# A change to a kernel

A Trainium2 kernel in raw Bass. Each change is traced through the code before it is run; then its result is given, and at the end why.

## The inputs

From the reference program:

~~~python
D_MODEL = 1024
BATCH = 1
SEQ = 512
DEPTH = 2
GRID_W = 64
CTX_LEN = 256
HEAD_DIM = 64
A_HEADS = 8
A_KV_HEADS = 2
B_HEADS = 8
Q_BLOCK = 128
NA_ROWS_MAX = 8
NA_COLS = 16
ROPE_THETA = 10000.0
GLA_HEADS = 4
GLA_DK = D_MODEL // 2
GLA_DV = D_MODEL
GLA_GATE_RANK = 16
GLA_GATE_NORM = 16.0
GLA_CHUNK = 64
N_EXPERTS = 16
EC_CAPACITY = 2
EXPERT_FF = 1024
N_EVEN = (DEPTH + 1) // 2
N_ODD = DEPTH // 2
ATTN_SIZES = (A_HEADS * HEAD_DIM, A_KV_HEADS * HEAD_DIM, A_KV_HEADS * HEAD_DIM, B_HEADS * HEAD_DIM, B_HEADS * HEAD_DIM, B_HEADS * HEAD_DIM)
ATTN_HEADS = (A_HEADS, A_KV_HEADS, A_KV_HEADS, B_HEADS, B_HEADS, B_HEADS)
ATTN_IN = A_HEADS * HEAD_DIM + 2 * A_KV_HEADS * HEAD_DIM + 3 * B_HEADS * HEAD_DIM
ATTN_MIX = (A_HEADS + B_HEADS) * HEAD_DIM
GLA_SIZES = (GLA_DK, GLA_DK, GLA_DV, GLA_DV, GLA_GATE_RANK, GLA_GATE_RANK)
GLA_IN = 2 * GLA_DK + 2 * GLA_DV + 2 * GLA_GATE_RANK
EPS = 1e-6
kernel_name = 'hybrid_gqa_natten_gla_ecmoe_prefix'
~~~

The reference program's inputs, by name, type and shape:

~~~text
x: float32 [1, 512, 1024]
c: float32 [1, 1024]
ctx: float32 [1, 256, 1024]
c_ctx: float32 [1024]
ada_w: float32 [2, 1024, 6144]
ada_b: float32 [2, 6144]
norm1_g: float32 [2, 1024]
norm2_g: float32 [2, 1024]
attn_w_in: float32 [1, 1024, 2304]
attn_w_out: float32 [1, 1024, 1024]
a_q_norm: float32 [1, 64]
a_k_norm: float32 [1, 64]
b_q_norm: float32 [1, 64]
b_k_norm: float32 [1, 64]
na_rpb: float32 [1, 8, 15, 31]
gla_w_in: float32 [1, 1024, 3104]
gla_gk_w_f: float32 [1, 16, 512]
gla_gk_b_f: float32 [1, 512]
gla_gk_w_b: float32 [1, 16, 512]
gla_gk_b_b: float32 [1, 512]
gla_o_norm: float32 [1, 256]
gla_w_out: float32 [1, 1024, 1024]
moe_router: float32 [2, 1024, 16]
moe_w_gate: float32 [2, 16, 1024, 1024]
moe_w_up: float32 [2, 16, 1024, 1024]
moe_w_down: float32 [2, 16, 1024, 1024]
~~~

## The kernel

This version passes the check below. Parts that the changes do not touch are left out, as marked.

~~~python
from collections import namedtuple
from contextlib import ExitStack
# ... lines 3 to 8 stand in the diff
ALU = mybir.AluOpType
ACT = mybir.ActivationFunctionType
X_AXIS = mybir.AxisListType.X
def named(**things):
    return namedtuple("Named", list(things))(**things)
P = 128
D = 1024
KD = D // P
LAT, CTX = 512, 256
TOK = LAT + CTX
LT, CT = LAT // P, CTX // P
TT = LT + CT
# ... lines 21 to 25 left out
E = 16
FF = 1024
CAP_L, CAP_C = 2 * LAT // E, 2 * CTX // E
G_H, G_DK, G_DV, CHUNK = 4, 128, 256, 64
EPS = 1e-6
MASKED = -1e30
BW = 512
SLOTS = 6
# ... lines 34 to 38 left out
def shape_constants():
# ... lines 40 to 57 left out
    out[:, C_FLIP:] = np.kron(np.eye(2), np.eye(GRID_W)[::-1])
    return out
def build(nc, A, out, stop=None):
    ctx = ExitStack()
    with ctx:
        def sb(name, shape, dt=F32):
            return ctx.enter_context(nc.sbuf_tensor(name, shape, dt))
# ... lines 65 to 71 stand in the diff
        SC = sb("SC", [P, KD, 2])
        SCT = sb("SCT", [P, 2, KD, 2])
        MCOL = sb("MCOL", [P, 2, 48, 2])
        ACOL = sb("ACOL", [P, 2, 2, KD, 2])
        MROW = sb("MROW", [P, 2, D])
        GA = sb("GA", [P, 2, HD])
        GB = sb("GB", [P, 2])
        RW = sb("RW", [P, 2, KD, E])
        ONORM = sb("ONORM", [P, G_DV])
# ... lines 81 to 97 stand in the diff
        ACC = [nc.dram_tensor(f"moe_sum_{l}", ((TOK, LAT)[l], D), F32, kind="Internal").ap() for l in range(2)]
        ACT_CONSTS, POOL_CONSTS = 16 * 4, 16 * 16
        passed = sem("passed")
        plan = [(("ada", 0, c), c) for c in range(4)]
# ... lines 102 to 108 left out
        place, filled = {}, [0] * SLOTS
# ... lines 110 to 112 left out
        slot_full = [sem(f"slot_full{s}") for s in range(SLOTS)]
        slot_free = [sem(f"slot_free{s}") for s in range(SLOTS)]
        consts_loaded, small_loaded = sem("consts_loaded"), sem("small_loaded")
        engine_done = {k: sem(f"phase_done_{k}") for k in ("pe", "dve", "act", "pool")}
        def slot(name, k=KD):
            return RING[:, place[name][0], :].rearrange("p (k n) -> p k n", k=k)
# ... lines 119 to 127 stand in the diff
            return slot_free[place[name][0]]
        def begin(eng, me, n):
            for k, s in engine_done.items():
                if k != me:
                    eng.wait_ge(s, n)
        def end(eng, me):
            eng.drain().then_inc(engine_done[me], 1)
# ... lines 135 to 144 left out
        def dve_after(ins):
            steps["dve"] += 1
            ins.then_inc(dve_step, 1)
            nc.vector.wait_ge(dve_step, steps["dve"])
# ... lines 149 to 152 left out
        def pool_after(ins):
            steps["pool"] += 1
            ins.then_inc(pool_step, 1)
            nc.gpsimd.wait_ge(pool_step, steps["pool"])
        def group(tag, *names):
            return named(**{n: sem(f"{n}_{tag}") for n in names})
        def uses(sems, counts):
            sems = sems._asdict()
            out, before = [], {k: 0 for k in sems}
            for c in counts:
                out.append(named(**sems, n=named(**before)))
                before = {k: before[k] + c[k] for k in before}
            return out
# ... lines 166 to 170 left out
        prj = group("prj", "product", "squares", "inverse", "rstd", "v_out", "scaled", "stage",
                    "turned", "evac")
        att = group("att", "scores", "biased", "negmax", "probs", "normal", "turned", "evac_act",
                    "evac_dve", "mixed", "evac_mix")
        outp = uses(group("out", "gate_turned", "gate_act", "product", "added"),
# ... lines 176 to 186 stand in the diff
        mg = group("mg", "squares", "inverse", "rstd", "scaled", "turned", "evac")
        block = ctx.enter_context(nc.Block())
        wout_a2 = sem("wout_a2")
        wz_loaded = sem("wz_loaded")
        acc_cleared = [sem(f"moe_sum_cleared{l}") for l in range(2)]
# ... lines 192 to 197 stand in the diff
        ada_at |= {(2, 2 * i + 1): [x] for i, x in enumerate(ada_steps(0, (2, 3, 4, 5)))}
        ada_at |= {(3, 5 * i + 3): [x] for i, x in enumerate(ada_steps(1, range(6)))}
        ADA_ROWS = XR[0:2, 7800:8824]
        V = xr(0, TT, (A_KV + B_H) * HD)
        QK_A = RING[:, 2, 0:5 * TOK].rearrange("p (j t) -> p j t", j=5)
        QK_B = RING[:, 3:5, :].rearrange("p s n -> p (s n)")[:, 0:8 * TOK].rearrange("p (j t) -> p j t", j=8)
# ... lines 204 to 227 left out
        gates = [(d, j) for d in range(2) for j in range(G_H)]
# ... lines 229 to 248 left out
        def _(sp):
            sp.dma_start(H[:, 0:LT, :], A["x"][0].rearrange("(t p) d -> p t d", p=P)).then_inc(h_loaded, 16)
            def load(name, src, dst=None):
                s, n = place[name]
                if n:
                    sp.wait_ge(slot_free[s], n)
                sp.dma_start(slot(name) if dst is None else dst, src).then_inc(slot_full[s], 16)
            def load_ada(l, c):
                load(("ada", l, c), A["ada_w"][l].rearrange("(p k) n -> p k n", p=P)[:, :, c * BW:(c + 1) * BW])
            def after_phase(n):
                for done in engine_done.values():
                    sp.wait_ge(done, n)
            def load_experts(l, ready):
                w3 = [A[w][l].rearrange("e (p k) n -> p e k n", p=P)
                      for w in ("moe_w_gate", "moe_w_up", "moe_w_down")]
                def half_matrix(s, e):
                    return w3[s // 2][:, bass.ds(e, 1) if not isinstance(e, int) else slice(e, e + 1),
                                      4 * (s % 2):4 * (s % 2) + 4, :].rearrange("p e k n -> p (e k) n")
                for s, wait in ready:
# ... lines 268 to 278 stand in the diff
                     slot(("win", c))[:, :, 0:hi - lo])
            for c in range(2):
                load_ada(0, c)
            sp.dma_start(H[:, LT:TT, :], A["ctx"][0].rearrange("(t p) d -> p t d", p=P)).then_inc(h_loaded, 16)
# ... lines 283 to 292 left out
            sp.wait_ge(bias_copied, 48)
# ... lines 294 to 301 left out
            sp.wait_ge(att.scores, N_A)
# ... lines 303 to 311 left out
            load_experts(0, [(s, {0: lambda: sp.wait_ge(att.biased, B_H * LT),
# ... lines 313 to 323 left out
            sp.dma_start(out.rearrange("(t p) d -> p t d", p=P), H[:, 0:LT, :]).then_inc(out_stored, 16)
            sp.wait_ge(out_stored, 16)
        @block.tensor
        def _(pe):
            mm = nc.tensor.matmul
            def ada(where):
                for what, l, i in ada_at.get(where, ()):
                    if what == "chunk":
# ... lines 332 to 340 left out
                        last.then_inc(ada_s.product, 1)
# ... lines 342 to 376 left out
            def out_projection(l, tiles, MIXT):
# ... lines 378 to 383 left out
                for t in range(tiles):
                    if t >= 2:
                        pe.wait_ge(s.added, s.n.added + t - 1)
# ... lines 387 to 391 left out
                    last.then_inc(s.product, 1)
                pe.drain().then_inc(free(("wout", l, 0)), 1)
                pe.drain().then_inc(free(("wout", l, 1)), 1)
            def route(l, tiles):
# ... lines 396 to 403 left out
                n = NSLOT[l]
                for i in range(2):
                    last = nc.tensor.transpose(bank(4)[0:n, 128 + i * E:128 + (i + 1) * E],
                                               STAT[0:E, 96 + i * 96:96 + i * 96 + n], ident[0:E, 0:E])
# ... lines 408 to 456 stand in the diff
            for i in range(6):
                ada((0, i))
            end(pe, "pe")
            begin(pe, "pe", 1)
# ... lines 461 to 476 left out
            for u, (c, t) in enumerate(units):
# ... lines 478 to 486 left out
                last.then_inc(prj.product, 1)
# ... lines 488 to 494 left out
            def attend(first, N):
                for i in range(first, N + 3):
                    if i < N:
# ... lines 498 to 505 left out
                        mm(bank(b0 + 1)[:, 0:CTX], q, key[:, LAT:TOK], start=True, stop=True).then_inc(att.scores, 1)
# ... lines 507 to 675 left out
        def _(dve):
            v = nc.vector
            def ada(where):
                for what, l, i in ada_at.get(where, ()):
                    if what == "turn":
                        dve.wait_ge(ada_s.turned, 6 * l + i + 1)
                        v.tensor_tensor(MCOL[:, l, i * KD:(i + 1) * KD, :],
                                        bank(7)[:, 0:16].rearrange("p (k w) -> p k w", w=2),
                                        VCOL[:, l, i * KD:(i + 1) * KD].unsqueeze(2).to_broadcast([P, KD, 2]),
                                        ALU.add).then_inc(ada_s.cols, 1)
                        if i in (1, 4):
                            dve.wait_ge(ada_s.cols, 6 * l + i + 1)
                            at = 48 + KD * (i // 3)
# ... lines 689 to 691 left out
            def norm(l, w, tiles):
# ... lines 693 to 695 left out
                v.reciprocal(STAT[:, 8:8 + tiles], MSR[:, 0:tiles]).then_inc(s.inverse, 1)
                dve.wait_ge(s.rstd, s.n.rstd + 1)
                for t in range(tiles + 1):
                    if t < tiles:
                        v.tensor_scalar(xhat[:, t, :], H[:, t, :], MSR[:, t:t + 1], None, ALU.mult).then_inc(s.xhat, 1)
# ... lines 701 to 710 left out
            def residual(l, tiles):
# ... lines 712 to 716 left out
                for t in range(tiles):
                    dve.wait_ge(s.product, s.n.product + t + 1)
# ... lines 719 to 721 left out
                    v.engine_nop().then_inc(s.added, 1)
            def route(l, tiles):
# ... lines 724 to 732 left out
                v.tensor_tensor(lg[:, 0:tiles], ps, small[:, 0:tiles].unsqueeze(2).to_broadcast([P, tiles, E]),
                                ALU.subtract).then_inc(s.shifted, 1)
# ... lines 735 to 741 left out
                v.engine_nop().then_inc(s.aff, 1)
# ... lines 743 to 754 left out
                if tiles > LT:
                    dve_after(v.tensor_scalar(pack[:, CAP_L:96], idx[32:48, 0:CAP_C], float(LAT), None, ALU.add))
                    dve_after(v.tensor_copy(pack[:, 96 + CAP_L:192], work[32:48, 0:CAP_C]))
                v.engine_nop().then_inc(s.packed, 1)
                dve.wait_ge(s.routed, s.n.routed + 1)
                n = NSLOT[l]
                dve_after(v.memset(IDXT[:, :], 0))
                dve_after(v.tensor_copy(IDXT[0:n, 0:E], bank(4)[0:n, 128:128 + E]))
# ... lines 763 to 795 stand in the diff
                    dve.wait_ge((s.readback0, s.readback1)[t % 2], s.n.readback0 + 16 * (t // 2 + 1))
                    b = buf[:, t % 2, :]
                    dve_after(v.tensor_tensor(b, b, MROW[:, 0 if t < LT else 1, :], ALU.mult))
                    v.tensor_tensor(H[:, t, :], H[:, t, :], b, ALU.add).then_inc(s.added, 1)
# ... lines 800 to 803 left out
            v.tensor_tensor(SC[:, :, :], SCT[:, 0], cv, ALU.mult).then_inc(cond_ready, 1)
# ... lines 805 to 815 left out
            for u, (c, t) in enumerate([(c, t) for c in range(5) for t in range(TT)]):
                if c == 4:
                    dve.wait_ge(prj.product, u + 1)
                    v.engine_nop().then_inc(prj.scaled, 1)
# ... lines 820 to 867 left out
                v.engine_nop().then_inc(prj.stage, 1)
# ... lines 869 to 871 left out
            def softmax(first, N):
                nbias = 0
                for i in range(first, N + 3):
                    if i < N:
# ... lines 876 to 879 left out
                        if u.biased:
                            nbias += 1
                            lo = (u.head * NSH + (ROWS - 2 - 2 * u.t)) * GRID_W
                            v.tensor_tensor(bank(b0), bank(b0), BIAS[:, lo:lo + LAT], ALU.add).then_inc(att.biased, 1)
# ... lines 884 to 950 left out
            for h in range(G_H):
                for d in range(2):
# ... lines 953 to 963 left out
                    for eo in range(2):
                        sl = slice(eo * CHUNK, (eo + 1) * CHUNK)
                        last = v.tensor_tensor(qz4[:, :, eo, sl], q4[:, :, sl], e4[:, :, sl], ALU.mult)
                        dve_after(last)
                    v.engine_nop().then_inc(gs.qdec, 1)
# ... lines 969 to 972 left out
                    v.tensor_tensor(L.TMP[:, LAT:TOK], cum[:, cx:cx + 1].to_broadcast([P, CTX]), cum[:, LAT:TOK],
                                    ALU.subtract).then_inc(gs.diff, 1)
                    dve.wait_ge(gs.e_neg, n + 1)
                    v.tensor_tensor(L.KI, L.KI, GK[:, h, 0:LAT], ALU.mult).then_inc(gs.kinv, 1)
                    dve.wait_ge(gs.e_diff, n + 1)
                    v.tensor_tensor(L.KS, L.TMP, GK[:, h, :], ALU.mult).then_inc(gs.kst, 1)
                for d in range(2):
# ... lines 980 to 988 left out
                    v.engine_nop().then_inc(gs.a_out, 1)
                for i in range(2 * LT):
                    for d in range(2):
                        L = lanes[d]
                        if i < 2 * LT - 1:
# ... lines 994 to 999 left out
                            v.scalar_tensor_tensor(out=L.S[:, (i + 1) % 2, :], in0=L.S[:, i % 2, :],
                                                   scalar=L.DEC[:, c:c + 1], in1=bank(4 * d + 2)[:, 256:512],
                                                   op0=ALU.mult, op1=ALU.add).then_inc(gs.state, 1)
                        if i % 2:
# ... lines 1004 to 1008 left out
                            first = (i < LT)
                            if first:
                                v.tensor_copy(o, ob).then_inc(gs.o_out, 1)
                            else:
                                dve.wait_ge(gs.o_out, k - 1)
                                v.tensor_tensor(o, o, ob, ALU.add).then_inc(gs.o_out, 1)
# ... lines 1015 to 1021 left out
            for t in range(LT):
# ... lines 1023 to 1025 left out
                v.tensor_tensor(GO[:, t, :], GO[:, t, :], OG[:, t, :], ALU.mult).then_inc(mg.scaled, 1)
# ... lines 1027 to 1038 left out
        def _(act):
            a = nc.scalar.activation
            def ada(where):
                for what, l, i in ada_at.get(where, ()):
                    if what == "chunk":
                        act.wait_ge(ada_s.product, 12 * l + i + 1)
                        if i % 2 == 0 and (l, i) != (0, 0):
                            act.wait_ge(ada_s.turned, 6 * l + i // 2)
                        a(ADA_ROWS[:, (i % 2) * BW:(i % 2 + 1) * BW], bank(7)[0:2, :], ACT.Copy).then_inc(ada_s.rows, 1)
            def norm(l, w, tiles):
# ... lines 1049 to 1053 left out
                a(MSR[:, 0:tiles], STAT[:, 8:8 + tiles], ACT.Sqrt).then_inc(s.rstd, 1)
                for u in range(tiles):
                    act.wait_ge(s.turned, s.n.turned + u + 1)
                    st = 0 if u < LT else 1
                    for k in range(4):
                        last = a(UT[:, k, u * P:(u + 1) * P], bank(2 * (u % 2))[:, k * P:(k + 1) * P], ACT.Identity,
                                 bias=MCOL[:, l, 3 * w * KD + k, st:st + 1], scale=ACOL[:, l, w, k, st:st + 1])
# ... lines 1061 to 1089 stand in the diff
                    eng.dma_start(VCOL[:, l, at:at + KD * n].rearrange("p (v k) -> p v k", k=KD),
                                  src.rearrange("(v p k) -> p v k", p=P, k=KD)).then_inc(
                                      vec_loaded if at >= 64 else consts_loaded, 16)
            vectors(act, 0, ((64, A["c"][0]), (72, A["c_ctx"])))
# ... lines 1094 to 1121 left out
            for u, (c, t) in enumerate(act_units):
                b = bank(u % 4)
                act.wait_ge(prj.product, u + 1)
# ... lines 1125 to 1128 left out
                if c == 1:
                    a(V[:, t, 0:P], b[:, P:2 * P], ACT.Copy).then_inc(prj.v_out, 1)
                elif c == 3:
                    a(V[:, t, P:P + 256], b[:, 256:512], ACT.Copy).then_inc(prj.v_out, 1)
                elif c == 4:
                    a(V[:, t, P + 256:P + 512], b[:, 0:256], ACT.Copy).then_inc(prj.v_out, 1)
# ... lines 1135 to 1145 left out
            def exponentials(first, N):
                for i in range(first, N + 3):
# ... lines 1148 to 1157 left out
                    if first <= j < N:
# ... lines 1159 to 1161 left out
                        if heads[j].t < LT:
                            a(PROBT[:, j % 2, 0:LAT], bank(4), ACT.Copy).then_inc(att.evac_act, 1)
# ... lines 1164 to 1166 left out
                    if first <= j < N:
                        u = heads[j]
                        act.wait_ge(att.mixed, j + 1)
                        a(UT[u.base:u.base + HD, u.mix, u.t * P:(u.t + 1) * P], bank(6)[u.base:u.base + HD, 0:P],
                          ACT.Copy).then_inc(att.evac_mix, 1)
            exponentials(0, N_A)
            for i in range(1, BIAS_N, 2):
                act.wait_ge(bias_flipped, i + 1)
                a(BIAS[:, i * BW:(i + 1) * BW], bank(i % 4), ACT.Copy).then_inc(bias_evac_act, 1)
# ... lines 1176 to 1179 left out
            a(by_slice(MROW[:, 0, :]), bank(4, 2).rearrange("p (k x) -> p k x", k=KD), ACT.Copy).then_inc(outp[0].gate_act, 1)
# ... lines 1181 to 1207 left out
            for c in range(2):
                for j in range(G_H):
# ... lines 1210 to 1212 left out
                    else:
                        for lo, hi in ((0, LAT), (LAT, TOK)):
                            a(GK[:, j, lo:hi], out_bank()[:, 0:hi - lo], ACT.Copy).then_inc(gp.evac_act, 1)
                            n_out += 1
            for lo, hi in ((0, LAT), (LAT, TOK)):
                a(ZT[:, lo:hi], out_bank()[0:48, 0:hi - lo], ACT.Copy).then_inc(gp.evac_act, 1)
                n_out += 1
            for c in range(2, 4):
                for t in range(TT):
                    a(GV[:, t, (c - 2) * BW:(c - 1) * BW], out_bank(), ACT.Copy).then_inc(gp.evac_act, 1)
                    n_out += 1
            for c in range(4, 6):
                for t in range(LT):
                    a(OG[:, t, (c - 4) * BW:(c - 3) * BW], out_bank(), ACT.Silu).then_inc(gp.evac_act, 1)
                    n_out += 1
            for i, (d, j) in enumerate(gates):
# ... lines 1229 to 1232 left out
                a(GLN, bank(4 + 2 * (i % 2), 2)[:, 0:TOK], ACT.Abs, bias=bcol).then_inc(gp.gate_abs, 1)
# ... lines 1234 to 1239 left out
            for h in range(G_H):
# ... lines 1241 to 1251 left out
                for d in range(2):
                    L = lanes[d]
                    act.wait_ge(gs.kturned, 2 * h + d + 1)
                    a(L.KS, bank(4 * d, 2)[:, 0:TOK], ACT.Copy).then_inc(gs.kst_out, 1)
            end(act, "act")
            begin(act, "act", 11)
            for t in range(LT):
                for h in range(G_H):
                    a(xr(9216, G_DV), GO[:, t, h * G_DV:(h + 1) * G_DV], ACT.Square,
                      accum_out=STAT[:, 4 * t + h:4 * t + h + 1]).then_inc(mg.squares, 1)
                    act.wait_ge(mg.squares, 4 * t + h + 1)
            act.wait_ge(mg.inverse, 1)
            a(STAT[:, 0:16], STAT[:, 32:48], ACT.Sqrt).then_inc(mg.rstd, 1)
# ... lines 1265 to 1273 left out
            a(by_slice(MROW[:, 0, :]), bank(4, 2).rearrange("p (k x) -> p k x", k=KD), ACT.Copy).then_inc(outp[1].gate_act, 1)
# ... lines 1275 to 1283 left out
        def _(pool):
# ... lines 1285 to 1297 left out
            for at, src in ((80, A["gla_gk_b_f"]), (84, A["gla_gk_b_b"])):
                pool.dma_start(VCOL[:, 1, at:at + 4], src[0].rearrange("(j p) -> p j", p=P), allow_slow_non_contiguous=True).then_inc(small_loaded, 16)
# ... lines 1300 to 1307 left out
            def store_rows(l, tiles):
                s = norm_s[(l, 1)]
                for t in range(tiles):
                    pool.wait_ge(s.xhat, s.n.xhat + t + 1)
                    pool.dma_start(XH[l][t * P:(t + 1) * P, :], xhat[:, t, :]).then_inc((s.stored0, s.stored1)[t % 2], 16)
                pool.wait_ge(s.stored0, s.n.stored0 + 16 * ((tiles + 1) // 2))
# ... lines 1314 to 1346 stand in the diff
                buf = xr(0, 2, D)
                for t in range(tiles):
                    if t >= 2:
                        pool.wait_ge(s.added, s.n.added + t - 1)
                    pool.dma_start(buf[:, t % 2, :], ACC[l][t * P:(t + 1) * P, :]).then_inc((s.readback0, s.readback1)[t % 2], 16)
            pool_after(g.memset(WZ[:, :, :], 0.0))
# ... lines 1353 to 1411 left out
~~~

## The check

Each version is built for the chip and then run in the instruction-level simulator with its race detector on. The run must end, and the outputs must be finite and agree with the reference within bounds. A version can fail by a data race, a semaphore race, a deadlock, NaN or inf, wrong values, a read of memory that it has not written, or a refusal by the build. The simulator fills memory that was never written with NaN and refuses most reads of bytes that still belong to an earlier tile. The race detector takes semaphore waits and drains, with what follows from them, as order. Queue order serves between TensorE's matmuls and transposes, except in the row-tile case below; on another engine it does not order a compute instruction's write after an earlier compute instruction's read, whatever the distance. It also counts as data races, when nothing orders them, two engines on one PSUM bank and 32-partition quadrant, reads included; two matmuls from different row tiles of one tiling mode into one bank and quadrant; and two Pool instructions in which different Q7 cores both read or both write the same 16 partitions, the cores being counted from each operand's start partition. A wait on an engine's compute instruction covers its earlier compute instructions. Most reads of SBUF or PSUM bytes last written under another tensor's name are refused, padding included.

## Change 1, to the kernel above

~~~diff
--- before.py
+++ after.py
@@ -3,6 +3,8 @@
 import numpy as np
 import concourse.bass as bass
 from concourse import mybir
+F32R = mybir.dt.float32r
+WBUF = 3
 F32 = mybir.dt.float32
 U32 = mybir.dt.uint32
 I32 = mybir.dt.int32
@@ -65,7 +67,6 @@
         def sem(name):
             return ctx.enter_context(nc.semaphore(name))
         H = sb("H", [P, TT, D])
-        UT = sb("UT", [P, KD, TOK])
         RING = sb("RING", [P, SLOTS, SLOT])
         CONST = sb("CONST", [P, C_ALL])
         VCOL = sb("VCOL", [P, 2, 88])
@@ -81,17 +82,9 @@
         GKW = sb("GKW", [48, G_H * G_DK])
         WZ = sb("WZ", [P, KD, 48])
         STAT = sb("STAT", [P, 320])
-        XR = sb("XR", [P, 9984])
         PS = ctx.enter_context(nc.psum_tensor("PS", [P, 8 * BW], F32))
         def bank(b, n=1):
             return PS[:, b * BW:(b + n) * BW]
-        def xr(at, *shape):
-            n = int(np.prod(shape))
-            assert at + n <= 9984
-            v = XR[:, at:at + n]
-            return v if len(shape) == 1 else v.rearrange(
-                "p (a b) -> p a b" if len(shape) == 2 else "p (a b c) -> p a b c",
-                **dict(zip("abc", shape)))
         ident = CONST[:, C_ID:C_ID + P]
         RPB = nc.dram_tensor("rpb_scratch", (96 + B_H * DR * DC + 96,), F32, kind="Internal").ap()
         XH = [nc.dram_tensor(f"xhat_{l}", ((TOK, LAT)[l], D), F32, kind="Internal").ap() for l in range(2)]
@@ -119,9 +112,25 @@
         def wait_full(eng, name):
             s, n = place[name]
             eng.wait_ge(slot_full[s], 16 * (n + 1))
-        GATE, UP, DOWN = 1, 3, 5
-        def wait_product(eng, l, matrix, e):
-            eng.wait_ge(slot_free[matrix], e + (place[("moe", l, 0, matrix)][1] + 1))
+        GU, DN = 16, 8
+        def first_slice(e):
+            if isinstance(e, int):
+                return min(max(0, e * (GU + DN) - DN), E * (GU + DN))
+            return e * (GU + DN) - DN
+        def slices(e):
+            last = isinstance(e, int) and e == E
+            first = isinstance(e, int) and e == 0
+            gu = [] if last else [(i, i // 4, i % 4, e) for i in range(GU)]
+            dn = [] if first else [(i, i // 4, i % 4, e - 1) for i in range(GU, GU + DN)]
+            return [(x - (GU if last else 0), *rest) for x, *rest in gu + dn]
+        def buffer_of(e, i):
+            return (first_slice(e) + i) % WBUF if isinstance(e, int) else (first_slice(1) + i) % WBUF
+        def parts_done(e, i):
+            if isinstance(e, int):
+                g = first_slice(e) + i
+                return g - g // 4 + (0 if g % 4 == 3 else 1)
+            g = first_slice(1) + i
+            return (e - 1) * 18 + g - g // 4 + (0 if g % 4 == 3 else 1)
         def apart(eng):
             eng.sem_inc(passed, 1)
         def free(name):
@@ -176,11 +185,12 @@
                     [dict(gate_turned=1, gate_act=1, product=t, added=t) for t in (TT, LT)])
         routing = ("logits", "shifted", "exps", "aff", "turned", "packed", "routed", "gate_turned", "gate_act")
         rt = uses(group("route", *routing), [dict.fromkeys(routing, 1)] * 2)
-        once = ("silu", "hidden", "h_turned", "routes", "idx_next")
-        ahead = ("x_turned", "xt_act", "xt_dve", "ht_act", "ht_dve", "y_act", "y_dve")
-        moe = uses(group("moe", "zeroed", "gathered", "scattered", "readback0", "readback1", "added", *once, *ahead),
+        once = ("silu", "hidden", "h_turned", "routes", "idx_next", "ht_high", "ht_low", "y_act", "y_dve")
+        ahead = ("x_turned", "xt_act", "xt_dve", "xt_high", "xt_low")
+        moe = uses(group("moe", "zeroed", "gathered", "scattered", "readback0", "readback1", "added", *once, *ahead,
+                         "padded", "high", "low", "used"),
                    [dict(zeroed=1, gathered=16 * (E + 1), scattered=16 * (E + 1), readback0=8 * t, readback1=8 * t,
-                         added=t, **dict.fromkeys(once, E), **dict.fromkeys(ahead, E + 1)) for t in (TT, LT)])
+                         added=t, padded=1, high=24 * E, low=18 * E, used=24 * E, **dict.fromkeys(once, E), **dict.fromkeys(ahead, E + 1)) for t in (TT, LT)])
         gp = group("gp", "product", "evac_act", "z_out", "gate_x", "gate_abs", "gate_exp", "gate_ln", "cum", "raw")
         gs = group("gs", "e_pos", "e_neg", "diff", "e_diff", "qdec", "kinv", "kst", "kturned", "kst_out",
                    "s0", "s0_out", "a_done", "a_out", "upd", "state", "o_done", "o_out")
@@ -192,6 +202,21 @@
         IDXT, GATET = sb("IDXT", [96, E + 1], I32), sb("GATET", [96, E])
         IDXG, IDXS, GCUR = sb("IDXG", [96, 1], I32), sb("IDXS", [96, 1], I32), sb("GCUR", [96, 1])
         NSLOT = [CAP_L + CAP_C, CAP_L]
+        NPAD = CAP_L + CAP_C
+        with ExitStack() as shared:
+            UT = shared.enter_context(nc.sbuf_tensor("UT", [P, KD, TOK], F32))
+            XR = shared.enter_context(nc.sbuf_tensor("XR", [P, 9984], F32))
+        WSPLIT = sb("WSPLIT", [P, WBUF, 2, D], F32R)
+        sb("XR_below", [P, 9984 - 4 * KD * NPAD])
+        XSPLIT = sb("XSPLIT", [P, 2, KD, NPAD], F32R)
+        HSPLIT = sb("HSPLIT", [P, 2, KD, NPAD], F32R)
+        def xr(at, *shape):
+            n = int(np.prod(shape))
+            assert at + n <= 9984
+            v = XR[:, at:at + n]
+            return v if len(shape) == 1 else v.rearrange(
+                "p (a b) -> p a b" if len(shape) == 2 else "p (a b c) -> p a b c",
+                **dict(zip("abc", shape)))
         def ada_steps(l, vectors):
             return [x for v in vectors for x in (("chunk", l, 2 * v), ("chunk", l, 2 * v + 1), ("turn", l, v))]
         ada_at = {(0, i): [x] for i, x in enumerate(ada_steps(0, (0, 1)))}
@@ -268,11 +293,16 @@
                     wait()
                     sp.wait_ge(slot_free[s], place[("moe", l, 0, s)][1])
                     sp.dma_start(RING[:, s, :].rearrange("p (k n) -> p k n", k=4), half_matrix(s, 0)).then_inc(slot_full[s], 16)
-                with sp.Fori(1, E) as e:
-                    for s in range(SLOTS):
+                def refill(slots, e):
+                    for s in slots:
                         sp.wait_ge(slot_free[s], e + place[("moe", l, 0, s)][1])
                         sp.dma_start(RING[:, s, :].rearrange("p (k n) -> p k n", k=4), half_matrix(s, e)
                                      ).then_inc(slot_full[s], 16)
+                refill(range(4), 1)
+                with sp.Fori(2, E) as e:
+                    refill(range(4), e)
+                    refill(range(4, 6), e - 1)
+                refill(range(4, 6), E - 1)
             def load_win(c):
                 lo, hi = c * BW, min((c + 1) * BW, ATTN_IN)
                 load(("win", c), A["attn_w_in"][0].rearrange("(p k) n -> p k n", p=P)[:, :, lo:hi],
@@ -408,49 +438,54 @@
                 last.then_inc(s.routed, 1)
             def experts(l):
                 s, n = moe[l], NSLOT[l]
-                XG, XT, HID, HT = xr(0, D), xr(1024, KD, 96), xr(1792, D), xr(2816, KD, 96)
+                XG, HID = xr(0, D), xr(1792, D)
                 def turn_rows(src, done):
                     for k in range(KD):
                         last = nc.tensor.transpose(bank(6 + k // 4)[:, (k % 4) * P:(k % 4) * P + n],
                                                    src[0:n, k::KD], ident[0:n, 0:n])
                     last.then_inc(done, 1)
+                def product(e, i, sl, k, first, out, X):
+                    if k == 3:
+                        pe.wait_ge(slot_free[sl], place[("moe", l, 0, sl)][1] + 1 + (e if sl < 4 else e - 1))
+                    else:
+                        pe.wait_ge(s.low, s.n.low + parts_done(e, i))
+                    w, kk = WSPLIT[:, buffer_of(e, i)], (sl % 2) * 4 + k
+                    for x_part, w_part in ((0, 0), (0, 1), (1, 0)):
+                        for nn in range(2):
+                            last = mm(bank(out + nn)[0:NPAD, :], X[:, x_part, kk, :], w[:, w_part, nn * BW:(nn + 1) * BW],
+                                      start=(kk == 0 and x_part + w_part == 0), stop=(kk == KD - 1 and x_part == 1))
+                    last.then_inc(s.used, 1)
+                def step(e):
+                    first, final = isinstance(e, int) and e == 0, isinstance(e, int) and e == E
+                    for i, sl, k, _ in slices(e):
+                        if sl == 0 and k == 0:
+                            pe.wait_ge(s.xt_low, s.n.xt_low + e + 1)
+                        if sl == 2 and k == 0:
+                            pe.wait_ge(s.gathered, s.n.gathered + e * 16 + 32)
+                            if not first:
+                                pe.wait_ge(s.ht_low, s.n.ht_low + e)
+                            apart(pe)
+                            turn_rows(XG, s.x_turned)
+                        if sl == 4 and k == 0:
+                            pe.wait_ge(s.ht_low, s.n.ht_low + e)
+                            if not (isinstance(e, int) and e == 1):
+                                pe.wait_ge(s.y_act, s.n.y_act + e - 1)
+                                pe.wait_ge(s.y_dve, s.n.y_dve + e - 1)
+                        product(e, i, sl, k, first, (0, 2, 4)[sl // 2], XSPLIT if sl < 4 else HSPLIT)
+                    if not final:
+                        pe.wait_ge(s.hidden, s.n.hidden + e + 1)
+                        pe.wait_ge(s.xt_act, s.n.xt_act + e + 2)
+                        pe.wait_ge(s.xt_dve, s.n.xt_dve + e + 2)
+                        apart(pe)
+                        turn_rows(HID, s.h_turned)
                 pe.wait_ge(s.gathered, s.n.gathered + 16)
                 turn_rows(XG, s.x_turned)
-                with pe.Fori(0, E) as e:
-                    pe.wait_ge(s.xt_act, s.n.xt_act + e + 1)
-                    pe.wait_ge(s.xt_dve, s.n.xt_dve + e + 1)
-                    for sl in range(4):
-                        pe.wait_ge(slot_full[sl], e * 16 + 16 * (place[("moe", l, 0, sl)][1] + 1))
-                        w = RING[:, sl, :].rearrange("p (k n) -> p k n", k=4)
-                        for k in range(4):
-                            for nn in range(2):
-                                last = mm(bank(2 * (sl // 2) + nn)[0:n, :], XT[:, (sl % 2) * 4 + k, 0:n],
-                                          w[:, k, nn * BW:(nn + 1) * BW], start=(sl % 2 == 0 and k == 0),
-                                          stop=(sl % 2 == 1 and k == 3))
-                        last.then_inc(slot_free[sl], 1)
-                    pe.wait_ge(s.gathered, s.n.gathered + e * 16 + 32)
-                    pe.wait_ge(s.ht_act, s.n.ht_act + e + 1)
-                    pe.wait_ge(s.ht_dve, s.n.ht_dve + e + 1)
-                    apart(pe)
-                    turn_rows(XG, s.x_turned)
-                    pe.wait_ge(s.hidden, s.n.hidden + e + 1)
-                    pe.wait_ge(s.xt_act, s.n.xt_act + e + 2)
-                    pe.wait_ge(s.xt_dve, s.n.xt_dve + e + 2)
-                    apart(pe)
-                    turn_rows(HID, s.h_turned)
-                    pe.wait_ge(s.ht_act, s.n.ht_act + e + 2)
-                    pe.wait_ge(s.ht_dve, s.n.ht_dve + e + 2)
-                    pe.wait_ge(s.y_act, s.n.y_act + e + 1)
-                    pe.wait_ge(s.y_dve, s.n.y_dve + e + 1)
-                    for sl in range(4, 6):
-                        pe.wait_ge(slot_full[sl], e * 16 + 16 * (place[("moe", l, 0, sl)][1] + 1))
-                        w = RING[:, sl, :].rearrange("p (k n) -> p k n", k=4)
-                        for k in range(4):
-                            for nn in range(2):
-                                last = mm(bank(4 + nn)[0:n, :], HT[:, (sl - 4) * 4 + k, 0:n],
-                                          w[:, k, nn * BW:(nn + 1) * BW], start=(sl == 4 and k == 0),
-                                          stop=(sl == 5 and k == 3))
-                        last.then_inc(slot_free[sl], 1)
+                pe.wait_ge(s.padded, s.n.padded + 1)
+                step(0)
+                step(1)
+                with pe.Fori(2, E) as e:
+                    step(e)
+                step(E)
             pe.wait_ge(consts_loaded, ACT_CONSTS)
             pe.wait_ge(small_loaded, POOL_CONSTS)
             pe.wait_ge(cond_ready, 1)
@@ -763,33 +798,65 @@
                 dve_after(v.tensor_copy(GATET[0:n, :], bank(4)[0:n, 128 + E:128 + 2 * E]))
             def experts(l):
                 s, n = moe[l], NSLOT[l]
-                XT, HID, HT = xr(1024, KD, 96), xr(1792, D), xr(2816, KD, 96)
+                XT, HID = xr(1024, KD, NPAD), xr(1792, D)
                 SIL, Y = xr(3584, D), xr(4608, D)
-                ZERO = xr(5700, D)
-                v.memset(ZERO, 0.0).then_inc(s.zeroed, 1)
-                v.memset(STAT[:, 296:297], 0.0).then_inc(s.ht_dve, 1)
-                v.memset(STAT[:, 297:298], 0.0).then_inc(s.y_dve, 1)
-                def modulate():
+                dve_after(v.memset(Y, 0.0))
+                v.engine_nop().then_inc(s.zeroed, 1)
+                if n < NPAD:
+                    zeros = Y[:, 0:KD * (NPAD - n)].rearrange("p (k t) -> p k t", k=KD)
+                    v.tensor_copy(XT[:, :, n:], zeros)
+                    for part in range(2):
+                        dve_after(v.tensor_copy(HSPLIT[:, part, :, n:], zeros))
+                v.engine_nop().then_inc(s.padded, 1)
+                def modulate(e):
+                    dve.wait_ge(s.x_turned, s.n.x_turned + e + 1)
                     for k in range(4, KD):
                         b = bank(7)[:, (k - 4) * P:(k - 4) * P + n]
                         for st, lo, hi in ((0, 0, CAP_L), (1, CAP_L, n))[:1 if n == CAP_L else 2]:
                             last = v.tensor_scalar(XT[:, k, lo:hi], b[:, lo:hi], ACOL[:, l, 1, k, st:st + 1],
                                                    MCOL[:, l, 3 * KD + k, st:st + 1], ALU.mult, ALU.add)
                     last.then_inc(s.xt_dve, 1)
-                dve.wait_ge(s.x_turned, s.n.x_turned + 1)
-                modulate()
-                with dve.Fori(0, E) as e:
-                    dve.wait_ge(s.silu, s.n.silu + e + 1)
-                    wait_product(dve, l, UP, e)
-                    v.tensor_tensor(HID[0:n], SIL[0:n], bank(2, 2)[0:n], ALU.mult).then_inc(s.hidden, 1)
-                    dve.wait_ge(s.x_turned, s.n.x_turned + e + 2)
-                    modulate()
-                    dve.wait_ge(s.h_turned, s.n.h_turned + e + 1)
-                    v.tensor_copy(HT[:, 4:8, 0:n], bank(7).rearrange("p (k t) -> p k t", t=P)[:, :, 0:n]
-                                  ).then_inc(s.ht_dve, 1)
+                def lower_rows(e):
+                    dve.wait_ge(s.xt_high, s.n.xt_high + e + 1)
+                    v.tensor_tensor(XSPLIT[:, 1], XT, XSPLIT[:, 0].bitcast(F32), ALU.subtract).then_inc(s.xt_low, 1)
+                def lower_hidden(e):
+                    dve.wait_ge(s.ht_high, s.n.ht_high + e + 1)
+                    v.tensor_tensor(HSPLIT[:, 1, :, 0:n], bank(6, 2).rearrange("p (k t) -> p k t", t=P)[:, :, 0:n],
+                                    HSPLIT[:, 0, :, 0:n].bitcast(F32), ALU.subtract).then_inc(s.ht_low, 1)
+                def weigh(e):
                     dve.wait_ge(s.routes, s.n.routes + e + 1)
-                    wait_product(dve, l, DOWN, e)
+                    dve.wait_ge(s.used, s.n.used + first_slice(e + 2))
                     v.tensor_scalar(Y[0:n, BW:D], bank(5)[0:n], GCUR[0:n, :], None, ALU.mult).then_inc(s.y_dve, 1)
+                def step(e):
+                    first, final = isinstance(e, int) and e == 0, isinstance(e, int) and e == E
+                    second = isinstance(e, int) and e == 1
+                    if final:
+                        lower_hidden(e - 1)
+                        weigh(e - 2)
+                    for i, sl, k, _ in slices(e):
+                        dve.wait_ge(s.high, s.n.high + first_slice(e) + i + 1)
+                        w = WSPLIT[:, buffer_of(e, i)]
+                        v.tensor_tensor(w[:, 1], RING[:, sl, k * D:(k + 1) * D], w[:, 0].bitcast(F32), ALU.subtract
+                                        ).then_inc(slot_free[sl] if k == 3 else s.low, 1)
+                        if i == 3 and not first and not final:
+                            lower_hidden(e - 1)
+                            if not second:
+                                weigh(e - 2)
+                        if i == 11:
+                            modulate(e + 1)
+                        if i == (GU - 1 if first else GU + 2):
+                            dve.wait_ge(s.silu, s.n.silu + e + 1)
+                            dve.wait_ge(s.used, s.n.used + first_slice(e) + GU)
+                            v.tensor_tensor(HID[0:n], SIL[0:n], bank(2, 2)[0:n], ALU.mult).then_inc(s.hidden, 1)
+                            lower_rows(e + 1)
+                modulate(0)
+                lower_rows(0)
+                step(0)
+                step(1)
+                with dve.Fori(2, E) as e:
+                    step(e)
+                step(E)
+                weigh(E - 1)
                 buf = xr(0, 2, D)
                 dve.wait_ge(rt[l].gate_act, rt[l].n.gate_act + 1)
                 for t in range(TT if l == 0 else LT):
@@ -1061,29 +1128,63 @@
                     last.then_inc(s.evac_act, 1)
             def experts(l):
                 s, n = moe[l], NSLOT[l]
-                XT, HT, SIL, Y = xr(1024, KD, 96), xr(2816, KD, 96), xr(3584, D), xr(4608, D)
-                a(STAT[:, 298:299], STAT[:, 304:305], ACT.Copy).then_inc(s.ht_act, 1)
-                a(STAT[:, 299:300], STAT[:, 304:305], ACT.Copy).then_inc(s.y_act, 1)
-                def modulate():
+                XT, SIL, Y = xr(1024, KD, NPAD), xr(3584, D), xr(4608, D)
+                def modulate(e):
+                    act.wait_ge(s.x_turned, s.n.x_turned + e + 1)
                     for k in range(4):
                         b = bank(6)[:, k * P:k * P + n]
                         for st, lo, hi in ((0, 0, CAP_L), (1, CAP_L, n))[:1 if n == CAP_L else 2]:
                             last = a(XT[:, k, lo:hi], b[:, lo:hi], ACT.Identity, bias=MCOL[:, l, 3 * KD + k, st:st + 1],
                                      scale=ACOL[:, l, 1, k, st:st + 1])
                     last.then_inc(s.xt_act, 1)
-                act.wait_ge(s.x_turned, s.n.x_turned + 1)
-                modulate()
-                with act.Fori(0, E) as e:
-                    wait_product(act, l, GATE, e)
-                    a(SIL[0:n], bank(0, 2)[0:n], ACT.Silu).then_inc(s.silu, 1)
-                    act.wait_ge(s.x_turned, s.n.x_turned + e + 2)
-                    modulate()
+                def higher_rows(e):
+                    act.wait_ge(s.xt_act, s.n.xt_act + e + 1)
+                    act.wait_ge(s.xt_dve, s.n.xt_dve + e + 1)
+                    a(XSPLIT[:, 0], XT, ACT.Copy).then_inc(s.xt_high, 1)
+                def higher_hidden(e):
                     act.wait_ge(s.h_turned, s.n.h_turned + e + 1)
-                    a(HT[:, 0:4, 0:n], bank(6).rearrange("p (k t) -> p k t", t=P)[:, :, 0:n], ACT.Copy
-                      ).then_inc(s.ht_act, 1)
+                    a(HSPLIT[:, 0, :, 0:n], bank(6, 2).rearrange("p (k t) -> p k t", t=P)[:, :, 0:n], ACT.Copy
+                      ).then_inc(s.ht_high, 1)
+                def weigh(e):
                     act.wait_ge(s.routes, s.n.routes + e + 1)
-                    wait_product(act, l, DOWN, e)
+                    act.wait_ge(s.used, s.n.used + first_slice(e + 2))
                     a(Y[0:n, 0:BW], bank(4)[0:n], ACT.Copy, scale=GCUR[0:n, :]).then_inc(s.y_act, 1)
+                def step(e):
+                    first, final = isinstance(e, int) and e == 0, isinstance(e, int) and e == E
+                    second = isinstance(e, int) and e == 1
+                    if final:
+                        higher_hidden(e - 1)
+                        weigh(e - 2)
+                    for i, sl, k, owner in slices(e):
+                        if k == 0:
+                            act.wait_ge(slot_full[sl], (owner + place[("moe", l, 0, sl)][1] + 1) * 16)
+                        if not first or i >= WBUF:
+                            act.wait_ge(s.used, s.n.used + first_slice(e) + i + 1 - WBUF)
+                        a(WSPLIT[:, buffer_of(e, i), 0], RING[:, sl, k * D:(k + 1) * D], ACT.Copy).then_inc(s.high, 1)
+                        if i == 3 and not first and not final:
+                            higher_hidden(e - 1)
+                            if not second:
+                                weigh(e - 2)
+                        if i == 10:
+                            act.wait_ge(s.used, s.n.used + first_slice(e) + GU // 2)
+                            if not first:
+                                act.wait_ge(s.hidden, s.n.hidden + e)
+                            a(SIL[0:n], bank(0, 2)[0:n], ACT.Silu).then_inc(s.silu, 1)
+                        if i == 11:
+                            modulate(e + 1)
+                        if i == (GU - 1 if first else GU + 2):
+                            act.wait_ge(s.used, s.n.used + first_slice(e) + GU)
+                            higher_rows(e + 1)
+                modulate(0)
+                if n < NPAD:
+                    act.wait_ge(s.padded, s.n.padded + 1)
+                higher_rows(0)
+                step(0)
+                step(1)
+                with act.Fori(2, E) as e:
+                    step(e)
+                step(E)
+                weigh(E - 1)
             def vectors(eng, l, what):
                 for at, src in what:
                     n = int(np.prod(src.shape)) // D
@@ -1314,33 +1415,42 @@
                 pool.wait_ge(s.stored1, s.n.stored1 + 16 * (tiles // 2))
             def experts(l):
                 s, n = moe[l], NSLOT[l]
-                XG, Y, ZERO = xr(0, D), xr(4608, D), xr(5700, D)
+                XG, Y = xr(0, D), xr(4608, D)
                 tiles = TT if l == 0 else LT
+                def gather(e):
+                    pool.wait_ge(s.x_turned, s.n.x_turned + e)
+                    pool.wait_ge(s.gathered, s.n.gathered + e * 16)
+                    g.tensor_copy(IDXG[0:n, :], IDXT[0:n, bass.ds(e, 1)]).then_inc(s.idx_next, 1)
+                    pool.wait_ge(s.idx_next, s.n.idx_next + e)
+                    apart(pool)
+                    pool.indirect_dma_start(XG[0:n, :], None, XH[l], bass.IndirectOffsetOnAxis(IDXG[0:n, 0:1], 0)
+                                            ).then_inc(s.gathered, 16)
+                def scatter(e):
+                    pool.wait_ge(s.scattered, s.n.scattered + e * 16 + 16)
+                    g.tensor_copy(IDXS[0:n, :], IDXT[0:n, bass.ds(e, 1)])
+                    g.tensor_copy(GCUR[0:n, :], GATET[0:n, bass.ds(e, 1)]).then_inc(s.routes, 1)
+                    pool.wait_ge(s.routes, s.n.routes + e + 1)
+                    pool.wait_ge(s.y_act, s.n.y_act + e + 1)
+                    pool.wait_ge(s.y_dve, s.n.y_dve + e + 1)
+                    apart(pool)
+                    pool.indirect_dma_start(ACC[l], bass.IndirectOffsetOnAxis(IDXS[0:n, 0:1], 0), Y[0:n, :], None,
+                                            compute_op=ALU.add).then_inc(s.scattered, 16)
                 pool_after(g.tensor_copy(IDXG[0:n, :], IDXT[0:n, 0:1]))
                 pool.indirect_dma_start(XG[0:n, :], None, XH[l], bass.IndirectOffsetOnAxis(IDXG[0:n, 0:1], 0)
                                         ).then_inc(s.gathered, 16)
                 pool.wait_ge(s.zeroed, s.n.zeroed + 1)
                 for t in range(tiles):
-                    pool.dma_start(ACC[l][t * P:(t + 1) * P, :], ZERO
+                    pool.dma_start(ACC[l][t * P:(t + 1) * P, :], Y
                                    ).then_inc(acc_cleared[l] if t < tiles - 1 else s.scattered, 16)
+                gather(1)
                 pool.wait_ge(acc_cleared[l], 16 * (tiles - 1))
-                with pool.Fori(0, E) as e:
-                    pool.wait_ge(s.x_turned, s.n.x_turned + e + 1)
-                    pool.wait_ge(s.gathered, s.n.gathered + e * 16 + 16)
-                    g.tensor_copy(IDXG[0:n, :], IDXT[0:n, bass.ds(e + 1, 1)]).then_inc(s.idx_next, 1)
-                    pool.wait_ge(s.idx_next, s.n.idx_next + e + 1)
-                    apart(pool)
-                    pool.indirect_dma_start(XG[0:n, :], None, XH[l], bass.IndirectOffsetOnAxis(IDXG[0:n, 0:1], 0)
-                                            ).then_inc(s.gathered, 16)
-                    pool.wait_ge(s.scattered, s.n.scattered + e * 16 + 16)
-                    g.tensor_copy(IDXS[0:n, :], IDXT[0:n, bass.ds(e, 1)])
-                    g.tensor_copy(GCUR[0:n, :], GATET[0:n, bass.ds(e, 1)]).then_inc(s.routes, 1)
-                    pool.wait_ge(s.routes, s.n.routes + e + 1)
-                    pool.wait_ge(s.y_act, s.n.y_act + e + 2)
-                    pool.wait_ge(s.y_dve, s.n.y_dve + e + 2)
-                    apart(pool)
-                    pool.indirect_dma_start(ACC[l], bass.IndirectOffsetOnAxis(IDXS[0:n, 0:1], 0), Y[0:n, :], None,
-                                            compute_op=ALU.add).then_inc(s.scattered, 16)
+                pool.wait_ge(s.scattered, s.n.scattered + 16)
+                gather(2)
+                with pool.Fori(2, E) as e:
+                    gather(e + 1)
+                    scatter(e - 2)
+                for e in (E - 2, E - 1):
+                    scatter(e)
                 pool.wait_ge(s.scattered, s.n.scattered + 16 * (E + 1))
                 pool.wait_ge(s.gathered, s.n.gathered + 16 * (E + 1))
                 pool.wait_ge(s.h_turned, s.n.h_turned + E)
~~~

### Trace

1. Hunks in order.
 - `F32R` and `WBUF = 3` are new.
 - `UT`, `XR` and `xr` move down into a `shared` stack that closes. `WSPLIT`, `XR_below`, `XSPLIT` and `HSPLIT` follow it.
 - `wait_product` gives way to `first_slice`, `slices`, `buffer_of` and `parts_done`.
 - The `moe` group gains `padded, high, low, used, xt_high, xt_low, ht_high, ht_low`.
 - SP refills slots 0-3 one expert ahead of slots 4-5.
 - PE runs three F32R products per slice on banks 0-5, with down(e-1) inside step e.
 - DVE computes low parts and frees slots. ACT computes high parts.
 - Pool splits into `gather` and `scatter`, and zeroes `ACC` from `Y`.

2. Space and aliasing. UT is 8*768*4 = 24576 B and WSPLIT is 3*2*1024*4 = 24576 B. XR is 39936 B, against 27648 + 6144 + 6144 = 39936 B. Nothing grows. XSPLIT covers XR words 6912-8447 and HSPLIT 8448-9983. The experts' XR views end at Y, 4608 + 1024 = 5632, so none overlaps the splits. `ADA_ROWS` (7800-8823) overlaps them, but its layer 1 steps carry phase key 3. Later readers of XR lie partly in omitted lines; the printed one, `xr(9216, G_DV)`, is written by ACT.

3. Slice numbering. `first_slice` gives 0, 16, 40, ..., 376 for e = 0, 1, 2, 16. Step 0 has 16 slices, steps 1-15 have 24, step 16 has 8 (slots 4 and 5, owner 15): 384 = 24*E in all. Symbolic `buffer_of` uses (16 + i) % 3. Since 24 is a multiple of 3, step 2 at 40 has the same remainder, 1, and 376 % 3 is 1 too. The rotation holds.

4. Does `parts_done` match the increments? DVE raises `low` for k = 0, 1, 2 and `slot_free` for k = 3. For g = 4, 4 - 1 + 1 = 4 (slices 0, 1, 2, 4). Each step of 24 gives 18, and the symbolic form adds (e-1)*18. The total is 288 = 18*E. For k = 3 PE waits for place + 1 + e, or e - 1 for slots 4-5, which is the owner's count. Both agree.

5. Could WSPLIT be overwritten early? ACT at slice g waits `used >= g + 1 - 3`, the product of slice g-3. PE passed that product only after DVE's subtraction, so the low half, written after `high`, is covered too. The first three writes of a layer fall on UT's bytes. ACT first passes `modulate(0)`, whose `x_turned` comes from PE after its routing reads. That closes it.

6. RING. ACT waits `slot_full` for the owner. DVE reads after `high` and frees on k = 3, so the free covers both readers. SP trips: refill 0-3 for expert 1 needs one free; at e = 2 slots 0-3 need two and slots 4-5 need one (down 0, step 1); the final refill needs 15 (down 14, step 15). The increment's owner is now DVE, but each later fill and use passes through SP's wait, so PE's increments elsewhere are ordered after DVE's.

7. XT and XSPLIT. `higher_rows(e+1)` waits `used >= first_slice(e) + 16`, all gate/up products of e, and `lower_rows` follows `xt_high`. Can `modulate(e+1)` overwrite XT while row subtraction e reads it? It waits for x_turned e+2. PE raises that at slot 2 of step e, after waiting `xt_low` e+1 at slot 0. Ordered for both engines.

8. PSUM. Banks 0-3 are rewritten in step e+1 only after `xt_low` e+2, which DVE issues after the silu wait and `hidden(e)`. Banks 4-5 wait `y_act` and `y_dve` e-1, skipped for e = 1 where no y exists. Banks 6-7 receive XG after `ht_low` e and HID after `xt_act`/`xt_dve` e+2. ACT reads both banks for `ht_high` before DVE does for `ht_low`. SIL is guarded by `hidden`; HID's overwrite follows h_turned through `ht_high`. No pair stays unordered.

9. Deadlock, step 0. PE passes slice 7, turns XG after gather 1, and runs slice 8. ACT's silu at i = 10 needs used 8; modulate(1) needs x_turned 2; at i = 15 both need used 16, reachable because slice 15 is already issued on both. Then hidden 1 lets PE turn HID. Step 1: ACT slice 3 needs used 17, PE's slice 0, which follows h_turned 1; `higher_hidden(0)` then passes.
 Middle trip e: at i = 3 `weigh(e-2)` needs used first_slice(e) and routes e-1. Pool issues that after gather(e+1), which needs only x_turned e+1 from step e-1. PE slot 2 needs gathered e+2, meaning gather(e+1). No cycle.
 Last step: higher and lower hidden 15, weigh 14, eight slices, then weigh 15 at used 384.

10. Counts. Gathers: the first, 1, 2, then 3-16, giving 17. Scatters: 0-13, 14, 15, plus the clear, giving 17. x_turned, xt_act, xt_high and xt_low reach 17; idx_next, silu, hidden, h_turned, ht and y reach 16. These equal `ahead` and `once`.

11. Pool and Y. The clearing DMAs read Y. Pool passes both `acc_cleared` and `scattered >= 16` before the first `routes`, and ACT/DVE's `weigh` writes Y only after `routes`. Later writes follow `scattered` the same way. GCUR is rewritten only after the previous scatter's y waits. Readback into `xr(0, 2, D)` follows y, h_turned and scattered.

12. Padding in layer 1, n = 64. DVE zeroes XT and both HSPLIT parts for columns 64-95 from Y[:, 0:256], after a waited memset. ACT waits `padded` before `higher_rows(0)`, PE before its first product. Are the early pad and Y writes behind Pool's row stores of `xhat`? The place of `xhat` and the phase calls are omitted. Were xhat in XR, its 6144 words would necessarily overlap the old `ZERO` at 5700-6723, written at this same point in layer 0. Nothing printed shows a missing order, though layer 1 is not proved by it.

13. Operands. Both F32R matmul operands are F32R tensors written by ACT or DVE. Outputs are 96 x 512 in one bank from partition 0. `lower_hidden` has one PSUM input, the PSUM limit for VectorE in the Trainium skill's "PSUM — Partial Sum Buffer". Start is kk 0 with parts 0,0; stop is the final x_part 1. Each bank has its own group. High*high, high*low and low*high drop only a tiny term.

14. Weighing. No certain fault appeared. The riskiest new access is ACT's write of WSPLIT over UT and over slice g-3, closed by `modulate(0)`'s `x_turned` wait and by the `used` wait. What remains is builder handling of F32R or loop expressions, and the unseen ordering around xhat. The forecast is a pass, with a data race as the main alternative.

Verdict before the run: it passes the check (chance of passing: 75 in 100).

### Result

The version passed the check.

## Why change 1 passed

A near version failed with a data race:

~~~text
RaceCondition: Single-core race (core 0)
WRITE(XR) without proper synchronization with prior op READ(XR) that updates scattered_moe to 32, but this WRITE only waited on scattered_moe >= 16. The prior op is SDMA packets on SWDGE queue 0 (qPoolDynamic) engines 0,1,2,3,4,5,6,7,8,9,10,11,12,13,14,15 (#37 on engine 0).
Prior Instruction I-11336 :  PL DMACopy out=[dt.float32@moe_sum_0_set:[[1024, 768], [1, 1024]]] in=[dt.float32@XR_set+4608:[[9984, 96], [1, 1024]], dt.int32@IDXS_set:[[1, 96], [1, 1]], R[Pool_last_index_11334]] queue=qPoolDynamic mode=Copy oob_is_err=True cce_op=AluOpType.add single_packet=False ant_dge_precooked=False  update:S[scattered_moe]+=16
[cut]
~~~

From that version to this one:

~~~diff
--- before.py
+++ after.py
@@ -115,5 +115,7 @@
         GU, DN = 16, 8
         def first_slice(e):
-            return e * (GU + DN) - DN if not isinstance(e, int) else max(0, e * (GU + DN) - DN)
+            if isinstance(e, int):
+                return min(max(0, e * (GU + DN) - DN), E * (GU + DN))
+            return e * (GU + DN) - DN
         def slices(e):
             last = isinstance(e, int) and e == E
@@ -1424,15 +1426,11 @@
                     pool.indirect_dma_start(XG[0:n, :], None, XH[l], bass.IndirectOffsetOnAxis(IDXG[0:n, 0:1], 0)
                                             ).then_inc(s.gathered, 16)
-                def gates(e):
-                    g.tensor_copy(GCUR[0:n, :], GATET[0:n, bass.ds(e, 1)]).then_inc(s.routes, 1)
                 def scatter(e):
                     pool.wait_ge(s.scattered, s.n.scattered + e * 16 + 16)
-                    pool_after(g.tensor_copy(IDXS[0:n, :], IDXT[0:n, bass.ds(e, 1)])) if isinstance(e, int) else \
-                        g.tensor_copy(IDXS[0:n, :], IDXT[0:n, bass.ds(e, 1)])
+                    g.tensor_copy(IDXS[0:n, :], IDXT[0:n, bass.ds(e, 1)])
+                    g.tensor_copy(GCUR[0:n, :], GATET[0:n, bass.ds(e, 1)]).then_inc(s.routes, 1)
+                    pool.wait_ge(s.routes, s.n.routes + e + 1)
                     pool.wait_ge(s.y_act, s.n.y_act + e + 1)
                     pool.wait_ge(s.y_dve, s.n.y_dve + e + 1)
-                    if not (isinstance(e, int) and e == E - 1):
-                        gates(e + 1)
-                        pool.wait_ge(s.routes, s.n.routes + e + 2)
                     apart(pool)
                     pool.indirect_dma_start(ACC[l], bass.IndirectOffsetOnAxis(IDXS[0:n, 0:1], 0), Y[0:n, :], None,
@@ -1448,5 +1446,4 @@
                 pool.wait_ge(acc_cleared[l], 16 * (tiles - 1))
                 pool.wait_ge(s.scattered, s.n.scattered + 16)
-                gates(0)
                 gather(2)
                 with pool.Fori(2, E) as e:
~~~

The tightest spot is Y: Pool's scatter DMA reads it, and ACT and DVE then write the next expert's two halves over it through `weigh`. In this version `scatter(e)` waits `s.scattered, s.n.scattered + e * 16 + 16`, which means scatter e-1 has landed. Only then does it issue the GCUR copy with `.then_inc(s.routes, 1)`. `weigh(e)` waits for routes e+1, so no write to Y starts before that DMA has finished reading.

In the near version, `gates(e + 1)` stood inside `scatter(e)` before that scatter's own DMA. At e = 0 only the clear had been waited for, scattered 16. `gates(1)` then raised routes to 2, which let `weigh(1)` write Y while scatter 0 read it. The message fits: the prior op reads XR from word 4608, which is Y, raises scattered_moe to 32, and the write had waited only for 16. The write's own instruction is not printed; it is likely an ACT or DVE `weigh`.

The rule is in the message: a compute engine's write over bytes that a DMA reads must be ordered, directly or through other engines' signals, after that DMA has completed, here after the semaphore value that it produces.

The `min` clamp closes a separate risk. Unclamped, `first_slice(17)` is 400 against 384 products, so `weigh(15)` would likely hang (not run).

On a chip. No chip run of this version is shown, and a pass in the simulator leaves that open.

The trace in hindsight. Step 11 decided it: `weigh` writes Y only after `routes`, itself after `scattered`, and "Later writes follow `scattered` the same way" is exactly what the near version broke. Step 9's final count, "weigh 15 at used 384", also covers the clamp. Step 14 ranked WSPLIT as riskiest, though the near failure lay in Y.

Step 9 is false in "which needs only x_turned e+1": `gather(e+1)` also waits gathered (e+1)*16 and idx_next e+1, and `scatter(e-2)` waits scattered (e-1)*16 before routes. All come from earlier gathers, scatters or Pool itself, so no cycle follows. Step 1 is inexact too: only `UT` and `XR` stand in the `shared` stack; `xr` is defined after it, below `HSPLIT`.

Steps 2, 5 and 12 rested partly on left-out lines (XR's later readers, the order after routing, xhat's place). The pass settles those doubts and the builder ones for the checker.

To carry over. When software-pipelining a loop whose DMA reads a buffer that other engines refill, check that the signal permitting the refill is issued after a wait on that DMA's own completion count, not the previous one's. Check also that lookahead counts stop at the total actually produced.
